# A change to a kernel

A Trainium2 kernel in Tile. Each change is traced through the code before it is run; then its result is given, and at the end why.

## The inputs

From the reference program:

~~~python
D_MODEL = 1024
BATCH = 1
SEQ = 512
DEPTH = 2
N_MIXERS = 2
ALPHA = (2 * DEPTH) ** 0.25
BETA = (8 * DEPTH) ** -0.25
LN_EPS = 1e-5
N_A = (DEPTH + 1) // 2
N_B = DEPTH // 2
D_FF = 2816
ML_HEADS = 4
ML_DQK = D_MODEL // (2 * ML_HEADS)
ML_DV = D_MODEL // ML_HEADS
ML_QK = ML_HEADS * ML_DQK
ML_PROJ = 2 * ML_QK + 2 * D_MODEL + 4 * ML_HEADS
CHUNK = 64
HEAD_DIM = 64
N_Q_HEADS = D_MODEL // HEAD_DIM
N_KV_HEADS = 4
GROUP = N_Q_HEADS // N_KV_HEADS
WINDOW = 128
BLOCK = 128
AT_PROJ = (N_Q_HEADS + 2 * N_KV_HEADS) * HEAD_DIM
MASK_VALUE = -1e30
HG_HEADS = 4
HG_DIM = 128
HG_WIDTH = HG_HEADS * HG_DIM
HG_CHUNK = 64
NSA_HEADS = 8
NSA_KV_HEADS = 2
NSA_GROUP = NSA_HEADS // NSA_KV_HEADS
NSA_DIM = 64
NSA_WIDTH = NSA_HEADS * NSA_DIM
NSA_KV_WIDTH = NSA_KV_HEADS * NSA_DIM
CMP_LEN = 32
CMP_STRIDE = 16
CMP_HIDDEN = 256
SLC_LEN = 64
SLC_TOP = 16
SLC_QBLOCK = 32
WINDOW_2 = 512
SWA_QBLOCK = 128
N_BRANCH = 3
MIX_WIDTH = HG_WIDTH + NSA_WIDTH
ROPE_THETA = 10000.0
def setup_inputs(seed=0):
    out = dict(first_inputs(seed))
    for name, value in second_inputs(seed + 1).items():
        if name != "x":
            out[name + "_2"] = value
    return out
def setup_inputs(seed=0):
    import zlib
    import numpy as np
    out = dict(_drawn_inputs(seed))
    spreads = {}
    factors = {'ml_norm_g': 8.0,
     'at_sink': 8.0,
     'hg_lb_logits_2': 8.0,
     'q_gain_2': 7.082,
     'k_gain_2': 7.718,
     'cmp_pe_k_2': 7.852}
    for name, (base, spread) in spreads.items():
        noise = np.random.default_rng([zlib.crc32(name.encode()), seed]).standard_normal(out[name].shape)
        drawn = base * np.exp(spread * noise) if base else spread * noise
        out[name] = __import__('jax').numpy.asarray(drawn.astype(out[name].dtype))
    for name, factor in factors.items():
        out[name] = (out[name] * factor).astype(out[name].dtype)
    return out
~~~

## The kernel

This version passes the check below. Parts that the changes do not touch are left out, as marked.

~~~python
from collections import deque
from contextlib import ExitStack
import numpy as np
import concourse.bass as bass
import concourse.tile as tile
from concourse import mybir
F32 = mybir.dt.float32
F32R = mybir.dt.float32r
I32 = mybir.dt.int32
AF = mybir.ActivationFunctionType
OP = mybir.AluOpType
AX = mybir.AxisListType
PSUM = bass.MemoryType.PSUM
# ... lines 14 to 29 left out
MP, MF = 4, 3
AP, AF_, AK = 2, 3, 1
# ... lines 32 to 36 left out
    at = 0
# ... lines 38 to 43 left out
class Core:
    def __init__(self, ctx, tc, consts):
# ... lines 46 to 48 left out
        self.shared = ctx.enter_context(tc.tile_pool(name="b2", bufs=1))
        self.small = ctx.enter_context(tc.tile_pool(name="small", bufs=2))
        self.act = ctx.enter_context(tc.tile_pool(name="act", bufs=1))
        self.fill(ctx.enter_context(tc.tile_pool(name="fill0", bufs=1)), 192)
        self.wraw = ctx.enter_context(tc.tile_pool(name="wraw", bufs=3))
# ... lines 54 to 56 left out
        self.ps = ctx.enter_context(tc.tile_pool(name="ps", bufs=8, space=PSUM))
# ... lines 58 to 76 left out
        self.clock, self.side, self.ahead, self.behind = 0.0, [], [], None
# ... lines 78 to 99 left out
    def v(self, n, after=0.0):
        self.tv = max(self.tv, after) + 0.07 + n / 960
        return self.tv + 0.1
    def a(self, n, after=0.0):
        self.ta = max(self.ta, after) + 0.2 + n / 1400
        return self.ta + 0.1
    def run(self, *gens):
        now = 0.0
        st = [[g, w, 0.0, None, 0.0] for g, w in gens]
        while st:
            ready = []
            for s in st:
                if s[3] is not None and s[3]():
                    s[2], s[3] = max(s[2], now), None
                if s[3] is None:
                    ready.append(s)
            if not ready:
# ... lines 117 to 119 left out
            able = [s for s in ready if s[4] <= self.clock]
            if not able:
                self.tick(min(s[4] for s in ready) - self.clock + 1e-6)
# ... lines 123 to 126 left out
            if r is None:
                st.remove(s)
            elif callable(r):
                s[3] = r
            elif isinstance(r, tuple):
# ... lines 132 to 138 left out
        at, _ = CONST[name]
        return self.cc[:, at + i:at + i + n]
    def bank(self):
        return self.ps.tile([128, T], F32, name="b")
# ... lines 143 to 149 left out
    def raw(self, src, n):
        if self.ahead:
            return self.ahead.pop()
        w = self.wraw.tile([128, 1024], F32, name="wr")
        self.nc.sync.dma_start(w[:, :n], src)
        return w
    def weights(self, src, n=1024, at=None):
# ... lines 157 to 160 left out
        elif at:
# ... lines 162 to 184 left out
    def pre(self, srcs, ats=(), then=None):
        ws = [self.weights(s, at=a) for s, a in zip(srcs, (None,) * (len(srcs) - len(ats)) + tuple(ats))]
        ps = [self.bank() for _ in srcs]
        if self.behind:
            self.behind()
            self.behind = None
        for s in (HA, HB):
            self.flush(s.start)
            if then:
                then(s)
            for k in range(KD):
                for w, p in zip(ws, ps):
                    self.mm3(p[:, s], w, k, self.xh[k][:, s], self.xl[k][:, s], k == 0, k == KD - 1)
                    self.tick(0.33)
        return ps
    def gemms(self, jobs):
        units = deque()
        for j in jobs:
            if j[0] == "a":
                units.append((j[1], 1024))
            else:
                units.extend((s, 2 * j[2]) for s in j[1])
        ready = deque()
        def nxt():
            while units and len(ready) < 2:
                ready.append(self.weights(*units.popleft()))
            return ready.popleft()
        for j in jobs:
# ... lines 213 to 219 left out
            else:
# ... lines 221 to 223 left out
                ps = [self.bank() for _ in range(4)]
                mm = self.nc.tensor.matmul
                for kp in range(4):
                    h, l = nxt()
                    for i in range(2):
                        k = 2 * kp + i
                        wh, wl = h[:, i * n:(i + 1) * n], l[:, i * n:(i + 1) * n]
                        for t in range(4):
                            ts = slice(t * 128, (t + 1) * 128)
                            mm(ps[t][:, :n], self.xh[k][:, ts], wh, start=k == 0, stop=False)
                            mm(ps[t][:, :n], self.xh[k][:, ts], wl, start=False, stop=False)
                            mm(ps[t][:, :n], self.xl[k][:, ts], wh, start=False, stop=k == KD - 1)
                            yield 0.65 * n / 512
                j[3](ps)
    def ffn(self, w_in, w_out, half, post, tail=None, normed=False):
        nc, tc = self.nc, self.tc
        NP2 = NM // 2
        with tc.tile_pool(name="h", bufs=1) as hp:
# ... lines 242 to 246 left out
            def whole(s):
                for i, n in enumerate(parts):
# ... lines 249 to 281 left out
            def moving(n, k):
                if n in ("p1", "p2"):
                    k, s = (k, HA) if n == "p1" else (k + 4, HA)
                elif n in ("p3", "p4"):
# ... lines 286 to 290 left out
            loads = deque((p, q) for ps in [(1, 2)] + [(p,) for p in range(3, NP2)] for qs in ((0, 1), (2, 3))
                          for p in ps for q in qs)
            slots, raws, n = [None] * 7, {}, [0]
            def fetch():
                while loads:
# ... lines 296 to 298 left out
                    p, q = slots[i] = loads.popleft()
                    w = self.wraw.tile([128, 1024], F32, name="wr") if i < 3 else wide("er", 4, F32)
# ... lines 301 to 310 left out
            def weight(st):
                p, x = st
# ... lines 313 to 316 left out
                elif x == "p5":
# ... lines 318 to 325 left out
                elif x == "p7":
# ... lines 327 to 331 left out
            P, A, G, V, U = {}, {}, {}, {}, {}
            def product(st, w):
                p, x = st
                P[x] = self.bank()
                for m in range(2):
                    for k in range(4):
                        wk = tuple(a[:, m * T + k * 128:m * T + k * 128 + 128] for a in w)
                        self.mm3(P[x][:, m * 256:m * 256 + 256], wk, None, *moving(x, k), k == 0, k == 3)
                        self.tick(0.36)
            def pairs(a):
                return a.rearrange("p (m t) -> p m t", m=2)
            def after(st):
                p, x = st
                add = nc.vector.tensor_add
                b = P.pop(x)
                if x == "p1":
                    A[p] = self.act.tile([128, T], F32, name="lns1") if p % 2 else hp.tile([128, T], F32, name="ua")
                    nc.scalar.activation(A[p], b, AF.Copy)
                elif x == "p2":
                    G[p] = hp.tile([128, T], F32, name="ga", bufs=2)
                    add(G[p], A[p], b)
                    nc.scalar.activation(G[p], G[p], AF.Silu)
                elif x == "p6":
                    add(A[p], A[p], b)
                elif x == "p7":
                    V[p] = hp.tile([128, T], F32, name="va")
                    add(V[p], A[p], b)
                elif x == "p5":
                    U[p] = self.act.tile([128, T], F32, name="lns2")
                    add(A[p], A[p], b)
                    add(U[p], V[p], b)
                elif x == "p3":
                    h[p] = wide(f"h{p}", dt=F32)
                    a, u = A.pop(p), U.pop(p)
                    add(a, a, b)
                    nc.scalar.activation(a, a, AF.Silu)
                    nc.vector.scalar_tensor_tensor(pairs(h[p])[:, :, HB], pairs(u), -half, pairs(a), op0=OP.mult,
                                                   op1=OP.mult)
                elif x == "p4":
                    v = V.pop(p)
                    add(v, v, b)
                    nc.vector.scalar_tensor_tensor(pairs(h[p])[:, :, HA], pairs(v), -half, pairs(G.pop(p)), op0=OP.mult,
                                                   op1=OP.mult)
            steps = [(p, x) for p in (1, 2) for x in ("p1", "p2")]
            steps += [(p, x) for p in (1, 2) for x in ("p6", "p7", "p5", "p3", "p4")]
            steps += [(p, x) for p in range(3, NP2) for x in ("p1", "p2", "p6", "p7", "p5", "p3", "p4")]
            ready = deque()
            def ahead(i, k):
                while len(ready) < k and i + len(ready) < len(steps):
                    ready.append(weight(steps[i + len(ready)]))
            def then(s):
                whole(s)
                if s is HB:
                    fetch()
                    ahead(0, 2)
                    stage()
            ats = [(wide(f"h{i}"), wide(f"h{i - 1}")) for i in (10, 8, 6)]
            ps = self.pre([w_in[m, :, j] for m in range(2) for j in range(2)], ats, then)
            hh, hl, first = [], [], []
            pair = wide("hh0"), wide("hl0")
            def plain(i):
                if i == 1:
                    for m in range(2):
                        first.append(hp.tile([128, T], F32, name="ga", bufs=2))
                        nc.scalar.activation(first[m], ps[2 * m], AF.Silu)
                        nc.vector.scalar_tensor_tensor(first[m], ps[2 * m + 1], half, first[m], op0=OP.mult, op1=OP.mult)
                elif i == 2:
                    for m in range(2):
                        for a, o in zip(pair, (hh, hl)):
                            o.append(a[:, m * T:m * T + T])
                        self.split(hh[m], hl[m], first[m])
                elif i == 5:
                    for k in range(4):
                        self.split(self.xh[k][:, HB], self.xl[k][:, HB], staged["t4"][:, k * 256:k * 256 + 256])
            names = [None, "t2h", "t2l", "t3h", "t3l", "t1h", "t1l", "s2"] + ["er"] * 4
            def halves(k):
                while len(hh) <= k:
                    p = len(hh) // 2
                    a = [wide(n, 4 if n == "er" else 1) for n in (names[p], names[11] if p == 1 else f"h{p - 1}")]
                    self.split(*a, h[p])
                    for i, o in zip(a, (hh, hl)):
                        o.extend(i[:, m * T:m * T + T] for m in range(2))
            units = [(0, (i, min(i + 8, NM))) for i in (0, 8)]
            loaded = {}
            for i, st in enumerate(steps):
                ahead(i, 3)
                product(st, ready.popleft())
                plain(i)
                after(st)
                if i == len(steps) - 3:
                    loaded[units[0]] = self.out_load(w_out, units[0])
                    halves(5)
                elif i == len(steps) - 2:
                    loaded[units[1]] = self.out_load(w_out, units[1])
                    halves(9)
            self.out_gemm(w_out, hh, hl, NM, post, tail or FT, loaded, halves)
    def out_gemm(self, w_out, hh, hl, nk, post, tail, loaded=None, need=None):
        self.run((self.out_head(w_out, hh, hl, nk, post, KD - tail, loaded, need), 1.0))
        self.out_tail(w_out, hh, hl, nk, post, tail)
    def out_part(self, o, u, w, hh, hl, s, first, last):
        k0, k1 = u[1]
        for k in range(k0, k1):
            self.mm3(o, w, k - k0, hh[k][:, s], hl[k][:, s], first and k == k0, last and k == k1 - 1)
            yield 0.65 * (s.stop - s.start) / T
    def out_load(self, w_out, u, at=None):
        d, (k0, k1) = u
        return self.weights(w_out[d, :, k0 * 128:k1 * 128], (k1 - k0) * 128, at)
    def out_done(self, d, p, post, head):
        self.nc.vector.scalar_tensor_tensor(self.x[d], self.x[d], post.scale, p, op0=OP.mult, op1=OP.add)
        post.early(self, d, head)
        if d == head - 1:
            self.later(post.mid(self, head), "mid")
    def out_head(self, w_out, hh, hl, nk, post, head, loaded=None, need=None):
        post.begin(self)
        seq = [(d, (i, min(i + 8, nk))) for d in range(head) for i in range(0, nk, 8)]
        held = loaded or {}
        for i, u in enumerate(seq):
            for v in seq[i:i + 2]:
                if v not in held:
                    held[v] = self.out_load(w_out, v)
            if i == len(seq) - 1:
                self.first_tail(w_out, nk, head)
            d, (k0, k1) = u
            if need:
                need(k1 - 1)
            if k0 == 0:
                p = self.bank()
            yield from self.out_part(p, u, held[u], hh, hl, HT, k0 == 0, k1 == nk)
            if k1 == nk:
                self.out_done(d, p, post, head)
    def out_early(self, w_out, hh, hl, nk, post, head, order, ready, start):
        post.begin(self)
        yield lambda: ready(start)
        ws = [self.out_load(w_out, (d, (0, nk))) for d in range(head)]
        ps = [self.bank() for _ in range(head)]
        for n, k in enumerate(order):
            yield lambda: ready(k)
            for d, w in enumerate(ws):
                self.mm3(ps[d], w, k, hh[k], hl[k], n == 0, n == nk - 1)
                yield 0.65
        self.first_tail(w_out, nk, head)
        for d in range(head):
            self.out_done(d, ps[d], post, head)
    def first_tail(self, w_out, nk, head):
        u = head, (0, min(8, nk))
        self.held = {u: self.out_load(w_out, u)}
    def out_tail(self, w_out, hh, hl, nk, post, tail):
        head = KD - tail
        groups = [(i, min(i + 8, nk)) for i in range(0, nk, 8)]
        tails = [(d, g) for d in range(head, KD) for g in groups]
        back = tails[::-1]
        seq = [(u, HA) for u in tails] + [(u, HB) for u in back]
        place = {u: (tuple(self.xh[2 * i:2 * i + 2]), tuple(self.xl[2 * i:2 * i + 2])) for i, u in enumerate(back[:NX])}
        keep = set(back[:NK])
        held, banks, n = self.held, {}, 1
        for i, (u, s) in enumerate(seq):
            while n <= min(i + 1, len(seq) - 1):
                v, r = seq[n]
                if r is HA or v not in held:
                    held[v] = self.out_load(w_out, v, place.get(v) if r is HA else None)
                n += 1
            d, g = u
            j, side = divmod(d - head, 2)
            if (s.start, j) not in banks:
                banks[s.start, j] = self.bank()
            o = banks[s.start, j][:, side * 256:side * 256 + 256]
            first, last = (g[0] == 0, g[1] == nk) if s is HA else (g[1] == nk, g[0] == 0)
            w = held[u] if s is HA and u in keep else held.pop(u)
            self.run((self.out_part(o, u, w, hh, hl, s, first, last), 1.0))
            if last and side == (1 if s is HA else 0):
                self.flush("mid")
                for e in (0, 1):
                    post.join(self, head + 2 * j + e, s, banks[s.start, j][:, e * 256:e * 256 + 256])
                if j == (tail // 2 - 1 if s is HA else 0):
                    self.later(post.tail(self, s, head), s.start)
        if post.final:
            self.flush()
    def token_sums(self, parts, s):
        n = (s.stop - s.start) // 128
        p = self.bank()
        for j, a in enumerate(parts):
# ... lines 513 to 522 left out
class LN:
# ... lines 524 to 532 left out
    def early(self, c, d, head):
        if d == 1:
            c.nc.vector.tensor_add(self.s1, c.x[0], c.x[1])
        elif d > 1:
# ... lines 537 to 552 left out
    def tail(self, c, s, head):
# ... lines 554 to 556 left out
        st = c.small.tile([128, 8], F32, name="lnst")
        nc.vector.tensor_copy(st[:, :2 * n], p[:, :2 * n])
        v = c.small.tile([128, 4], F32, name="lnv")
        nc.vector.tensor_mul(v[:, :n], st[:, :n], st[:, :n])
        nc.vector.tensor_sub(v[:, :n], st[:, n:2 * n], v[:, :n])
# ... lines 562 to 564 left out
        nc.vector.tensor_mul(r[:, n:2 * n], st[:, :n], r[:, :n])
# ... lines 566 to 641 left out
CFG = {'pre': 'c0 hq1 hf1 hf0', 'jobs': 'nq c1 hq0 hi kk hq2 hf2 hg0 vv hq3 hf3 hg1 hg2 hg3', 'seq': 4, 'gw': 42.0, 'nw': 62.0, 'hw': 32.4, 'hs': 'c', 'ns': 'hi', 'lags': (0, 1, 5, 7), 'lim': (5, 8, 1), 'lim0': (3, 2, 4), 'early': 3, 'ew': 20.0, 'eo': (0, 4, 6, 2, 1, 5, 3, 7), 'dve': 0, 'alt': 1, 'rq': 3.0, 'rk': 2.0, 'cd': 4.0}
PAIRS = [(s, j) for j in range(4) for s in range(j + 1)]
IDX = {p: i for i, p in enumerate(PAIRS)}
def mlstm(c, w_gate, w_qk, w_v, w_o, w_out, post):
    nc, tc = c.nc, c.tc
    R = 36
    with ExitStack() as ctx:
        P = ctx.enter_context(tc.tile_pool(name="ml", bufs=1))
# ... lines 650 to 668 left out
        def put_v(g):
            def f(ps):
                for t in range(4):
                    o = v[t][:, 2 * g:2 * g + 2, 0:256]
                    i = ps[t].rearrange("p (a b) -> p a b", a=2)
# ... lines 674 to 678 left out
        with tc.tile_pool(name="mlg", bufs=1) as G:
            order = [0, 4, 1, 5, 2, 6, 3, 7]
            ats = [tuple(tuple(P.tile([128, T], F32R, name=f"{x}{m + i}") for i in (0, 2)) for x in ("mh", "ml"))
                   for m in (1, 5)][:max(MP - 3, 0)]
            pre = c.pre([w_gate] + [w_qk[i] for i in order[:MP - 1]], ats)
            z = G.tile([128, T], F32, name="z")
            nc.scalar.activation(z, pre[0], AF.Identity, bias=c.k("gate_b"), scale=1.0)
            for i, p in zip(order, pre[1:]):
# ... lines 687 to 735 left out
        W = ctx.enter_context(tc.tile_pool(name="mlw", bufs=2))
# ... lines 737 to 743 left out
        def core():
            last = None
            for h in range(4):
# ... lines 747 to 781 left out
                for j in range(4):
# ... lines 783 to 801 left out
                    st = W.tile([128, 6], F32, name="st")
                    nc.vector.bn_stats(st, hj)
                    mv = W.tile([128, 2], F32, name="mv")
                    nc.vector.bn_aggr(mv, st)
# ... lines 806 to 830 left out
        c.out_gemm(w_out, hh, hl, KD, post, 6)
def pipeline(c, items, needs, stages, limit, lags=None):
    n, K = len(items), len(stages)
    pos = [0] * K
    at = [0.0] * n
    if lags:
        for t in range(n + max(lags)):
            if t < n:
                yield lambda: needs(items[t])
            for k, lag in enumerate(lags):
# ... lines 841 to 866 left out
        pe, at[i] = stages[k](items[i], at[i])
# ... lines 868 to 870 left out
def attn(c, w_q, w_k, w_v, w_out, post):
    nc, tc = c.nc, c.tc
    with ExitStack() as ctx:
        P = ctx.enter_context(tc.tile_pool(name="at", bufs=1))
        S = ctx.enter_context(tc.tile_pool(name="ats", bufs=1))
        W = ctx.enter_context(tc.tile_pool(name="atw", bufs=4))
# ... lines 877 to 902 left out
        def put_v(ps):
            for t in range(4):
                nc.scalar.activation(v[t], ps[t][:, :256], AF.Copy)
        nq = AP - 1
        pre = c.pre([w_k[0]] + [w_q[i] for i in range(nq)], [tuple(tuple(q[i][:, j] for j in range(2)) for i in (m, m - 1)) for m in (7, 5)][:max(AP - 3, 0)])
# ... lines 908 to 911 left out
        put_k(0)(pre[0])
        for i in range(nq):
            put_q(i)(pre[1 + i])
# ... lines 915 to 1002 left out
        early = c.out_early(w_out, hh, hl, KD, post, 2, range(KD), lambda k: f"o{k}" in done, 5)
        c.run((core, 60.0), (c.gemms(jobs), 5.2 * len(jobs)), (early, 10.0))
        c.out_tail(w_out, hh, hl, KD, post, 6)
# ... lines 1006 to 1010 left out
class Block2:
# ... lines 1012 to 1065 left out
    def layer(self, l, w, post):
        c = self.c
        nc, tc = c.nc, c.tc
        with ExitStack() as ctx:
            P = ctx.enter_context(tc.tile_pool(name="nm", bufs=1))
            W = ctx.enter_context(tc.tile_pool(name="nw", bufs=3))
# ... lines 1072 to 1083 left out
            KcS = self.P.tile([128, 2, 32], F32, name="KcS")
# ... lines 1085 to 1134 left out
            def put_hi(ps):
                for t in range(4):
                    HV.append(P.tile([128, 4, 128], F32, name=f"hv{t}"))
                    nc.scalar.activation(HV[t], ps[t].rearrange("p (a b) -> p a b", a=4), AF.Copy)
                done.add("hi")
            KS = []
            def put_kk(ps):
                KS.extend(P.tile([128, 2, 2, T], F32R, name=x) for x in ("Kh", "Kl"))
                last = None
                for t in range(5):
                    cur = None
                    if t < 4:
                        nc.vector.tensor_copy(GT[:, t], ps[t][:, 256:280])
                        cur = rope(ps[t][:, :256].rearrange("p (a b c) -> p a b c", a=2, b=2), CK[:, t], SK[:, t], 1.0)
# ... lines 1149 to 1163 left out
            def put_nq(ps):
                raw = P.tile([128, 4, T], F32, name="Kl")
                for t in range(4):
                    nc.scalar.activation(raw[:, t], ps[t], AF.Copy)
# ... lines 1168 to 1186 left out
            def put_vv(ps):
# ... lines 1188 to 1190 left out
                for t in range(4):
                    V.append(Vt[:, t])
                    nc.scalar.activation(V[t], ps[t][:, :256].rearrange("p (a b c) -> p a b c", a=2, b=2), AF.Copy)
# ... lines 1194 to 1251 left out
            def levels(hs):
# ... lines 1253 to 1318 left out
                for h in hs:
# ... lines 1320 to 1322 left out
                    for j, terms in enumerate((
# ... lines 1324 to 1327 left out
                        for n, (x, t) in enumerate(terms):
# ... lines 1329 to 1395 left out
                    for g in range(2):
                        nc.tensor.transpose(pt[:, g * 128:(g + 1) * 128],
                                            e[:, 4 * g:4 * g + 4].rearrange("p a b -> p (a b)"), c.ident)
                    nc.vector.tensor_copy(PcT[0][:, n], pt[:, :256].rearrange("p (g t) -> p g t", g=2))
                    done.add(f"p{n}")
            U, O, per = {}, {}, {}
            def scores(it, t):
                i, n, u = it
                b, g = divmod(u, 2)
                N = (n + 1) * 128
                if g == 0:
                    per[i, n, b] = [Y.tile([128, 2], F32, name=x, bufs=4) for x in ("nm", "sm")]
                nm, sm = per[i, n, b]
                p = c.bank()
                for x in KS:
                    nc.tensor.matmul(p[:, :N], Qs[:, i, g, N - 128:N], x[:, g, b, :N], start=x is KS[0], stop=x is KS[1])
                sc = Z.tile([128, T], F32, name="sc")
                nc.vector.tensor_tensor_reduce(sc[:, :N], p[:, :N], self.causal[:, T - N:], 1.0, -NEG, OP.add, OP.min,
                                               nm[:, g:g + 1])
                nc.scalar.activation(sc[:, :N], sc[:, :N], AF.Exp, bias=nm[:, g:g + 1], scale=-1.0,
                                     accum_out=sm[:, g:g + 1])
                U[it] = sc
                pe = 0.11 * max(n + 1, 2)
                return pe, c.a(N, c.v(N, c.clock + pe))
            def scale(it, t):
                i, n, u = it
                b, g = divmod(u, 2)
                if not g:
                    return 0, t
                N = (n + 1) * 128
                sm = per.pop((i, n, b))[1]
                nc.vector.reciprocal(sm, sm)
                for e in range(2):
                    sc = U[i, n, 2 * b + e][:, :N]
                    at = 12 * e + 3 * i + 1 + b
                    nc.vector.tensor_scalar(sc, sc, sm[:, e:e + 1], GT[:, n, at:at + 1], op0=OP.mult, op1=OP.mult)
                return 0, c.v(N + 200, t)
            def turn(it, t):
                i, n, u = it
                sc = U[it]
                pt = c.bank()
                for j in range(n + 1):
                    nc.tensor.transpose(pt[:, j * 128:(j + 1) * 128], sc[:, j * 128:(j + 1) * 128], c.ident)
                PT = W.tile([128, T], F32, name="PT")
                N = (n + 1) * 128
                U[it] = PT
                pe = 0.11 * (n + 1)
                if (u % 2 or n % 2) if CFG["alt"] else u % 2:
                    nc.scalar.activation(PT[:, :N], pt[:, :N], AF.Copy)
                    return pe, c.a(N, c.clock + pe)
                nc.vector.tensor_copy(PT[:, :N], pt[:, :N])
                return pe, c.v(N, c.clock + pe)
            def values(it, t):
                i, n, u = it
                b, g = divmod(u, 2)
                if not g:
                    return 0, t
                if n + b == 0:
                    O[i] = c.bank()
                o = [O[i][64 * e:64 * e + 64, n * 128:(n + 1) * 128] for e in range(2)]
                PT = [U.pop((i, n, 2 * b + e)) for e in range(2)]
                for j in range(n + 1):
                    for e in range(2):
                        nc.tensor.matmul(o[e], V[j][:, b, e], PT[e][:, j * 128:(j + 1) * 128], start=b + j == 0, stop=False)
                if b:
                    k = slice(32 * i, 32 * i + 31)
                    for e in range(2):
                        nc.tensor.matmul(o[e], vcd[k, e], PcT[0][k, n, e], start=False, stop=True)
                pe = 0.28 * (n + 1 + b)
                if n + u == 6:
                    hh[4 + i], hl[4 + i] = Qs[:, i, 0], Qs[:, i, 1]
                    c.split(hh[4 + i], hl[4 + i], O.pop(i))
                    c.v(T, c.a(T, c.clock + pe))
                    done.add(f"o{4 + i}")
                return pe, t
            put = {"c": put_c, "hf": put_f, "hq": put_hq, "hg": put_hg}
            first_, todo = CFG["pre"].split(), CFG["jobs"].split()
            if not l:
                more = [x for x in todo if x not in ("nq", "kk", "vv", "hi")][:P0]
                first_ += more
                todo = [x for x in todo if x not in more]
            spare = P.tile([128, 2, 2, T], F32R, name="Kl")
            ats = [tuple(tuple(a[:, i, j] for j in range(2)) for i in (m, m + 1)) for a, m in ((Qs, 0), (Qs, 2), (spare, 0))]
            ps = c.pre([w[x[:-1]][int(x[-1])] for x in first_], ats[:max(len(first_) - 3, 0)])
            def table(C, S, g, co, si, shape):
                g1, g2 = g[..., :32], g[..., 32:]
                if len(shape) == 3:
                    g1, g2 = (a[:, None, :].to_broadcast(shape) for a in (g1, g2))
                nc.vector.tensor_mul(C[..., :32], co, g1)
                nc.vector.tensor_mul(C[..., 32:], co, g2)
                nc.vector.scalar_tensor_tensor(S[..., :32], si, -1.0, g2, op0=OP.mult, op1=OP.mult)
                nc.vector.tensor_mul(S[..., 32:], si, g1)
            table(CQ, SQ, qg, cos, sin, [128, 4, 32])
            for b in range(2):
                table(CK[:, :, b], SK[:, :, b], kg[:, 1 + b], cos, sin, [128, 4, 32])
            table(CC, SC, kg[:31, 0], c.k("ccos", 0, 32)[:31], c.k("csin", 0, 32)[:31], [31, 32])
            for x, p in zip(first_, ps):
                put[x[:-1]](int(x[-1]))(p)
            items = [(i, n, u) for i in range(4) for n in range(4) for u in range(4)]
            def first():
                if not did:
                    did.append(1)
                    yield lambda: {"c0", "c1"} <= done
                    yield "at", c.clock + CFG['cd']
                    yield from compress()
            did = []
            def nsa():
                yield from first()
                yield lambda: {"c", "q", "k", "v", CFG["ns"]} <= done
                c.later(cmp_scores())
                yield 0.6
                yield from pipeline(c, items, lambda it: f"p{it[1]}" in done, (scores, scale, turn, values),
                                    lambda k: CFG["lim" if "p3" in done else "lim0"][k], CFG["lags"])
            def job(x):
                if x == "nq":
                    return "b", w[x], 512, lambda ps: c.later(put_nq(ps), "rope")
                if x == "kk":
                    return "b", w[x], 280, lambda ps: c.later(put_kk(ps), "rope"), lambda: {"q", "c"} <= done
                if x == "vv":
                    return "b", w[x], 256, put_vv, lambda: "k" in done
                if x == "hi":
                    return "b", w[x], 512, put_hi
                return "a", w[x[:-1]][int(x[-1])], put[x[:-1]](int(x[-1]))
            jobs = [job(x) for x in todo]
            if CFG["seq"]:
                c.run((c.gemms(jobs[:CFG["seq"]]), 1.0), (first(), 1.0))
            gens = [(c.gemms(jobs[CFG["seq"]:]), CFG["gw"]), (nsa(), CFG["nw"]), (hgrn(), CFG["hw"])]
            if CFG["early"] is None:
                c.run(*gens)
                c.out_gemm(w["out"], hh, hl, KD, post, 6)
            else:
                order = CFG["eo"]
                early = c.out_early(w["out"], hh, hl, KD, post, 2, order, lambda k: f"o{k}" in done, order[CFG["early"]])
                c.run(*gens, (early, CFG["ew"]))
                c.out_tail(w["out"], hh, hl, KD, post, 6)
def program(tc, d, out):
    with ExitStack() as ctx:
        c = Core(ctx, tc, d["consts"])
        nc = tc.nc
        w0 = c.raw(d["w_in"][0][0, :, 0], 1024)
        c.ahead.append(w0)
        c.load_x(d["xT"], HA)
        def behind():
            c.load_x(d["xT"], HB)
            c.load_consts()
        c.behind = behind
        b2 = Block2(ctx, c)
        with tc.tile_pool(name="b2t", bufs=1) as S:
            c.fill(S, 960)
            c.later(b2.setup(S), "setup")
            c.ffn(d["w_in"][0], d["w_out"][0], 0.5, LN(c, 0))
            c.flush("setup")
        mlstm(c, d["ml_gate"], d["ml_qk"], d["ml_v"], d["ml_o"], d["ml_out"], LN(c, 1))
        c.ffn(d["w_in"][1], d["w_out"][1], 0.5, LN(c, 2))
        c.ffn(d["w_in"][2], d["w_out"][2], 0.5, LN(c, 3))
        attn(c, d["at_q"], d["at_k"], d["at_v"], d["at_out"], LN(c, 4))
        c.ffn(d["w_in"][3], d["w_out"][3], 0.5, LN(c, 5, RMS(c.k("mix_g", 0, 8))), T4)
        for l in range(2):
            w = {n: d["b_" + n][l] for n in ("hf", "hq", "hg", "c", "hi", "nq", "kk", "vv", "w1", "out", "rope")}
            b2.layer(l, w, RMS(c.k("ffn_g", 8 * l, 8)))
            c.ffn(d["b_win"][l], d["b_wout"][l], 1.0, Out(out) if l else RMS(c.k("mix_g", 8, 8)), normed=True)
def _ct(a, n=128):
    K, N = a.shape
    return np.ascontiguousarray(a.reshape(K // 128, 128, N // n, n).transpose(2, 1, 0, 3)).reshape(N // n, 128, -1)
def _rt(a, n):
    K, N = a.shape
    return np.ascontiguousarray(a.reshape(K // 256, 2, 128, N // n, n).transpose(3, 0, 2, 1, 4)).reshape(
# ... lines 1563 to 1575 left out
def pack(I):
    I = {k: np.asarray(v) for k, v in I.items()}
# ... lines 1578 to 1581 left out
        at, n = CONST[name]
# ... lines 1583 to 1611 left out
    def w_out(a):
# ... lines 1613 to 1616 left out
    d["w_out"] = w_out(I["ffn_w_out"].reshape(4, -1, D))
    d["b_win"], d["b_wout"] = w_in(I["w_ffn_in_2"]), w_out(I["w_ffn_out_2"])
# ... lines 1619 to 1621 left out
    at = I["at_w_in"][0]
# ... lines 1623 to 1661 left out
~~~

## The check

Each version is built for the chip and then run in the instruction-level simulator with its race detector on. The run must end, and the outputs must be finite and agree with the reference within bounds. A version can fail by a data race, a semaphore race, a deadlock, NaN or inf, wrong values, a read of memory that it has not written, or a refusal by the build. The simulator fills memory that was never written with NaN and refuses most reads of bytes that still belong to an earlier tile. Tile gives a tile its slot at its first write; tiles of one tag take their slots in the order in which the code first writes them, while other ready work may be reordered; a deadlock over slots is found when the kernel is built. The race detector takes semaphore waits and drains, with what follows from them, as order. Queue order serves between TensorE's matmuls and transposes, except in the row-tile case below; on another engine it does not order a compute instruction's write after an earlier compute instruction's read, whatever the distance. It also counts as data races, when nothing orders them, two engines on one PSUM bank and 32-partition quadrant, reads included; two matmuls from different row tiles of one tiling mode into one bank and quadrant; and two Pool instructions in which different Q7 cores both read or both write the same 16 partitions, the cores being counted from each operand's start partition. A wait on an engine's compute instruction covers its earlier compute instructions. Most reads of SBUF or PSUM bytes last written under another tensor's name are refused, padding included.

## Change 1, to the kernel above

~~~diff
--- before.py
+++ after.py
@@ -413,17 +413,18 @@
                         o.extend(i[:, m * T:m * T + T] for m in range(2))
             units = [(0, (i, min(i + 8, NM))) for i in (0, 8)]
             loaded = {}
-            for i, st in enumerate(steps):
-                ahead(i, 3)
-                product(st, ready.popleft())
-                plain(i)
-                after(st)
-                if i == len(steps) - 3:
-                    loaded[units[0]] = self.out_load(w_out, units[0])
-                    halves(5)
-                elif i == len(steps) - 2:
-                    loaded[units[1]] = self.out_load(w_out, units[1])
-                    halves(9)
+            with tc.manual_schedule(engines={mybir.EngineType.PE, mybir.EngineType.DVE}):
+                for i, st in enumerate(steps):
+                    ahead(i, 3)
+                    product(st, ready.popleft())
+                    plain(i)
+                    after(st)
+                    if i == len(steps) - 3:
+                        loaded[units[0]] = self.out_load(w_out, units[0])
+                        halves(5)
+                    elif i == len(steps) - 2:
+                        loaded[units[1]] = self.out_load(w_out, units[1])
+                        halves(9)
             self.out_gemm(w_out, hh, hl, NM, post, tail or FT, loaded, halves)
     def out_gemm(self, w_out, hh, hl, nk, post, tail, loaded=None, need=None):
         self.run((self.out_head(w_out, hh, hl, nk, post, KD - tail, loaded, need), 1.0))
~~~

### Trace

1. The diff has one hunk, in `ffn`. The `for i, st in enumerate(steps)` loop moves unchanged under `tc.manual_schedule(engines={PE, DVE})`. It adds no tile, shape, index or operand. It touches the issue order of TensorE and VectorE instructions from `ahead`, `product`, `plain`, `after`, `out_load`, `halves` and any side work that `tick` drains. The tags involved include PSUM `b` (8 slots), `wr` (3), `er` (4), `ga` (2), `ua`, `va`, `lns1`, `lns2`, `h{p}`, `hh0`, `hl0` and the `t*` names.

2. What does the construct do? The Trainium skill does not say. The name and argument read as: PE and DVE issue in written order inside the block, and Tile still places waits and still orders ACT, SP and Pool work. Both `mybir.EngineType` members are used by plain name, and `mybir` is imported. On that reading the values are unchanged, and the new hazard is a slot wait at the head of a pinned queue. The Trainium skill, "PSUM — Partial Sum Buffer", states that the VectorE queue is strict FIFO and that matmuls start and complete in program order. A pinned instruction that waits for a slot blocks, on that reading, everything written behind it on its engine inside the block. The question for each tag: is a slot's release written later than the first write that needs it?

3. PSUM `b`. `pre` takes four banks `ps[0..3]`, plus those of `flush`. Trip 0, (1,p1): one bank, read at once by `nc.scalar.activation(A[p], b, AF.Copy)`. Trip 1, (1,p2): one bank, and `plain(1)` reads all four `ps`, freeing them. Peak shown is 4 + 2 = 6 of 8. Every later bank is popped by `b = P.pop(x)` in the same trip and read by `add`. A middle trip such as (5,p5) holds one bank until its two adds. Banks taken by side work in `tick` are left out. The printed lines give no bank shortage.

4. Tag `ga`, two slots. Trip 1, `plain(1)` runs before `after`: `first[0]` and `first[1]` are both `hp.tile([128, T], F32, name="ga", bufs=2)`. Each is first written by `nc.scalar.activation(first[m], ps[2 * m], AF.Silu)` and then by the DVE `scalar_tensor_tensor(first[m], ps[2 * m + 1], half, first[m], ...)`. Both slots are now taken.

5. Still in trip 1, `after((1,"p2"))` makes `G[1] = hp.tile(..., name="ga", bufs=2)`, the third tile of the tag. Its first write is `add(G[p], A[p], b)`, with `add = nc.vector.tensor_add`, a DVE instruction. It needs the slot of `first[0]` or `first[1]`. Their last readers are `self.split(hh[m], hl[m], first[m])` in `plain(2)`, one trip later in the code. So the release is written after the write that needs it.

6. How does the passing version survive? The scheduler may move ready work: the split of `first[0]` depends only on `plain(1)` and goes ahead of the blocked add. With DVE pinned, the add of `G[1]` stands before every DVE instruction of trip 2.

7. Does `split` use DVE? Its body is left out. One printed line bears on it: in `values`, `c.split(hh[4 + i], hl[4 + i], O.pop(i))` is followed by `c.v(T, c.a(T, c.clock + pe))`, which charges one ACT pass and then one DVE pass of T elements. There the source is a PSUM bank, and the Trainium skill, "GPSIMD Engine Reference", states that GpSimd has no PSUM access, so both readers of the source are ACT or DVE. The high half on ACT and the low half on DVE, as source minus high half, fits that charge. The DVE pass reads the source. Whether an SBUF source takes another engine is not printed; the call has the same three arguments in both places.

8. The cycle on those lines: the DVE add into `G[1]` waits for a `ga` slot. The slot waits for all accessors of `first[0]`, among them the DVE part of its split. That instruction is written in trip 2, behind the add on the pinned DVE queue. `first[1]` is in the same position, so neither slot frees. Neither side can start, whatever the timing.

9. If that were passed, is `ga` otherwise sound? Trip 3, (2,p2), takes `G[2]` after both splits: `G[1]` and `G[2]` fill the two slots. `G[1]` is released at trip 8, (1,p4), by `pairs(G.pop(p))`, and `G[2]` at trip 13. `G[3]` comes at trip 15. From there one tile is live per p. Only trip 1 is inverted.

10. Single-slot tags. `A[1]` is `lns1`, `A[2]` is `ua`; `A[1]` is popped at trip 7, (1,p3), and `A[3]` reuses `lns1` at trip 14. `A[2]` is popped at trip 12, well before `A[4]`. `V[1]` is written at trip 5 and popped at trip 8; `V[2]` comes at trip 10. `U[1]` in `lns2` runs from trip 6 to trip 7; `U[2]` starts at trip 11. Each release precedes the next first write. Among the earlier holders of `lns1` and `lns2` are those of `LN`, whose lines are partly left out.

11. Weights. `ahead(i, 3)` prepares up to three steps in front of `product`; `weight` and most of `fetch` are left out, so their slot counts cannot be run. Their PE readers come in step order, which pinning preserves.

12. Last trips. With D_FF = 2816, NM = 22 and NP2 = 11, giving 4 + 10 + 56 = 70 steps, if NM follows the reference width. Trip 67 is (10,p5): `halves(5)` splits `h[1]` into `t2h` and an `er` tile, then `h[2]` into `t2l` and `h1`, after the split that read `h[1]`. Trip 68 is (10,p3): `halves(9)` splits `h[3]` into `t3h`/`h2` and `h[4]` into `t3l`/`h3`. Each reuse of `h{p-1}` follows its reader. The `t2`/`t3` tiles feed `moving`, possibly for the p3 and p4 products of trips 68 and 69; that mapping is left out. An inversion there would come far later than trip 1.

13. Races and values. Data dependencies and bank serialisation are still derived by Tile, and no operand changed, so B, E, F and G have no source in the diff.

14. Weighing. The `ga` inversion of steps 4 to 8 is met in trip 1 of the first `ffn` call and does not depend on the schedule once DVE keeps written order. It rests on the reading of the construct in step 2 and on the DVE reader in `split` from step 7. A refusal of the block itself by the builder, or a split without DVE, are the alternatives, and neither is shown by a printed line. The forecast is a slot deadlock on tag `ga`, found when the kernel is built.

Verdict before the run: it deadlocks (chance of passing: 10 in 100).

### Result

The version deadlocked.

~~~text
DeadlockException: Deadlock detected!
Tile KcS_27258 (needed by I-28026, InstMemset from kernel.py::1232) is waiting for a slot of tag 'KcS' (without tag= or offset=, a tile's tag is its name) of pool 'b2' (bufs=1); all of that tag's slots are held by KcS_20001.
Tile wr_622 (needed by I-623, InstDMACopy from kernel.py::302) is waiting for a slot of tag 'wr' (without tag= or offset=, a tile's tag is its name) of pool 'wraw' (bufs=3); all of that tag's slots are held by wr_309, wr_311, wr_313.
Tile er_880 (needed by I-881, InstDMACopy from kernel.py::302) is waiting for a slot of tag 'er' (without tag= or offset=, a tile's tag is its name) of pool 'h' (bufs=4); all of that tag's slots are held by er_315, er_317, er_319, er_321.
Tile ga_572 (needed by I-573, InstTensorTensor from kernel.py::352) is waiting for a slot of tag 'ga' (without tag= or offset=, a tile's tag is its name) of pool 'h' (bufs=2); all of that tag's slots are held by ga_566, ga_569.
If the tiles on a line above must be live at the same time, raise bufs= for their tag or give some of them another tag.
  line 1658, in kernel: with tile.TileContext(nc) as tc:
~~~

## Trying a fix

Steps 4, 5 and 8 found this fault. The waiting `ga_572` is `G[1]`, needed by the TensorTensor I-573; the holders `ga_566` and `ga_569` are `first[0]` and `first[1]`. The repair must write both splits before I-573. The `wr`, `er` and `KcS` lines are likely consequences.

~~~diff
--- before.py
+++ after.py
@@ -419,5 +419,8 @@
                     product(st, ready.popleft())
                     plain(i)
-                    after(st)
+                    if i == 2:
+                        after(steps[1])
+                    if i != 1:
+                        after(st)
                     if i == len(steps) - 3:
                         loaded[units[0]] = self.out_load(w_out, units[0])
~~~

Trip 2 now writes both splits, then `G[1]`, then the `A[2]` copy, so each `ga` slot is released by earlier-written work. The (1,p2) bank stays live through one more product: at most 4 + 3 = 7 of 8 banks without side work. `P` keys differ, and `A[1]` is next changed in trip 4. No space is added. The left-out `weight`, `fetch` and `wide` lines may hide a second inversion on a pinned queue. Chance of passing: 66 in 100.

The patched version passed the check.

The pass confirms that the late split release was the fault and that it hid no second slot deadlock, such as on `wr`, `er` or `KcS`. It was not run on a chip. The patch cures the fault and keeps the whole block; it writes the add of `G[1]` behind the trip 2 product and splits. "The repair must write both splits" is too strong: `G[1]` needs one slot, so one split written earlier would free it.

## Why change 1 failed

The rule comes from the check's description: a tile gets its slot at its first write, and only other ready work may be reordered. Inside the block a pinned engine has no such other work, so the release that frees a slot for a first write must not depend on anything written behind that write in the block on that engine.

The same inverted lines stand in the passing kernel. There the scheduler was free to issue the splits before the add, and that freedom protected them. The build stops here.

On a chip. The build stops while the instructions are being ordered, so no program exists and nothing reaches a chip.

The trace in hindsight. Steps 4, 5 and 8 decided it and hold. Step 3 has a false sentence, without effect on the verdict: it says that every later bank is read by `add`, but the banks of the later p1 steps, from trip 2, (2,p1), on, are read by `nc.scalar.activation(A[p], b, AF.Copy)`. Step 2 guessed the meaning of `manual_schedule`; step 7 inferred a DVE reader in `split` from the `c.v(T, c.a(T, ...))` charge; steps 10 to 12 rested on left-out lines, NM included.

The first result settles that the builder accepts the block. The patched version shows that writing the splits first is enough, and that the `t2`/`t3` reuse raised in step 12 causes no deadlock. Neither run names the engine of `split`.

To carry over. When a change pins an engine to written order, list for each pool tag the first writes that exceed `bufs`, on that engine or feeding its instructions. Check that no access that must end before the slot frees stands behind the waiting instruction on the pinned engine, or depends on work that does. A later-written access on a free engine is safe when it depends neither on the waiting instruction nor on such work, be it through data, slots or the written order of another pinned engine.
